# A change to a kernel

A Trainium2 kernel in raw Bass. Each change is traced through the code before it is run; then its result is given, and at the end why.

## The inputs

From the reference program:

~~~python
D_MODEL = 1024
BATCH = 1
SEQ = 256
DEPTH = 2
DEC_BATCH = 8
DEC_SEQ = 1
PAST_LEN = 2048
PAGE_SIZE = 128
F32 = jnp.float32
EPS = 1e-6
CHUNK = 128
N_EVEN = (DEPTH + 1) // 2
N_ODD = DEPTH // 2
D_FF = 2816
SSD_D_INNER = 2 * D_MODEL
SSD_HEAD_DIM = 64
SSD_HEADS = SSD_D_INNER // SSD_HEAD_DIM
SSD_GROUPS = 4
SSD_D_STATE = 128
SSD_CONV = 4
SSD_CONV_CH = SSD_D_INNER + 2 * SSD_GROUPS * SSD_D_STATE
RET_HEADS = 4
RET_QK = D_MODEL
RET_V = 2 * D_MODEL
RET_DK = RET_QK // RET_HEADS
RET_DV = RET_V // RET_HEADS
ROPE_BASE = 10000.0
AB_SIZES = (SSD_D_INNER, SSD_CONV_CH, SSD_HEADS, RET_QK, RET_QK, RET_V, RET_V)
IN_AB = sum(AB_SIZES)
M_HEADS = 4
M_QK = D_MODEL // 2
M_V = D_MODEL
M_DK = M_QK // M_HEADS
M_DV = M_V // M_HEADS
C_SIZES = (M_QK, M_QK, M_V, M_HEADS, M_HEADS, M_V)
IN_C = sum(C_SIZES)
MEM_LEN = 256
X_HEADS = 4
X_HEAD_DIM = D_MODEL // X_HEADS
kernel_name = 'hybrid_ssd_retention_mlstm_macaron_step'
~~~

The reference program's inputs, by name, type and shape:

~~~text
x_prompt: float32 [1, 256, 1024]
x_sample: float32 [8, 1, 1024]
cache_mem_k: float32 [2, 8, 256, 4, 256]
cache_mem_v: float32 [2, 8, 256, 4, 256]
state_conv: float32 [1, 8, 3, 3072]
state_ssm: float32 [1, 8, 32, 64, 128]
state_ret: float32 [1, 8, 4, 256, 512]
state_mlstm_c: float32 [1, 8, 4, 128, 256]
state_mlstm_n: float32 [1, 8, 4, 128]
state_mlstm_m: float32 [1, 8, 4]
mem_prompt: float32 [1, 256, 1024]
norm_ffn1: float32 [2, 1024]
w_ffn1_in: float32 [2, 1024, 5632]
w_ffn1_out: float32 [2, 2816, 1024]
norm_mix: float32 [2, 1024]
w_in_ab: float32 [1, 1024, 11296]
ssd_conv_w: float32 [1, 4, 3072]
ssd_conv_b: float32 [1, 3072]
ssd_dt_bias: float32 [1, 32]
ssd_a_log: float32 [1, 32]
ssd_d: float32 [1, 32]
ssd_norm: float32 [1, 2048]
w_out_ab: float32 [1, 4096, 1024]
w_in_c: float32 [1, 1024, 3080]
mlstm_i_bias: float32 [1, 4]
mlstm_f_bias: float32 [1, 4]
mlstm_norm: float32 [1, 1024]
w_out_c: float32 [1, 1024, 1024]
norm_xattn: float32 [2, 1024]
norm_mem: float32 [2, 1024]
w_xq: float32 [2, 1024, 1024]
w_xkv: float32 [2, 1024, 2048]
w_xo: float32 [2, 1024, 1024]
norm_ffn2: float32 [2, 1024]
w_ffn2_in: float32 [2, 1024, 5632]
w_ffn2_out: float32 [2, 2816, 1024]
norm_final: float32 [1024]
~~~

## The kernel

This version passes the check below. Parts that the changes do not touch are left out, as marked.

~~~python
from contextlib import ExitStack
import numpy as np
import concourse.bass as bass
from concourse import mybir
F32 = mybir.dt.float32
F32R = mybir.dt.float32r
ALU = mybir.AluOpType
ACT = mybir.ActivationFunctionType
AX = mybir.AxisListType.X
P = 128
D = 1024
KD = D // P
NP = 256
NS = 8
T = NP + NS
FF = 2816
KF = FF // P
EPS = 1e-6
SSD_HEADS, SSD_P, SSD_G, SSD_N = 32, 64, 4, 128
SSD_IN = SSD_HEADS * SSD_P
CONV_CH = SSD_IN + 2 * SSD_G * SSD_N
CT = CONV_CH // P
# ... lines 23 to 28 left out
def build(nc, A, O):
    with ExitStack() as ctx:
# ... lines 31 to 33 left out
        def place(name, shape, dt=F32, at=None):
# ... lines 35 to 47 left out
        ones = place("ones", [P, P])
# ... lines 49 to 56 left out
        cols = place("cols", [P, 64])
# ... lines 58 to 72 left out
        REG = top[0]
# ... lines 74 to 80 left out
        bank_free = sem_of("bank_free")
# ... lines 82 to 108 left out
        def link(eng, which, ins):
            count[which] += 1
            ins.then_inc(order[which], 1)
            eng.wait_ge(order[which], count[which])
# ... lines 113 to 119 left out
            def act(S, e): pass
            def dve(S, e): pass
# ... lines 122 to 134 left out
        def behind(make):
# ... lines 136 to 256 left out
            def act(S, e):
                S.both(e, Linear.split_hi, S.eact, "act")
# ... lines 259 to 264 left out
            def dve(S, e):
                S.base = count["lin"]
                S.both(e, Linear.split_lo, S.edve, "dve")
                count["lin"] = S.base + S.per * (S.n // S.cpu)
# ... lines 269 to 300 left out
        def residual(W, n, kt, tiles, parts, rhs, scale, gcol, ready=None, cpu=1, hooks=None, by_token=False, kwise=None, final=None):
# ... lines 302 to 314 left out
            def act(e, l, par, use):
# ... lines 316 to 321 left out
                for t in range(l * tiles, (l + 1) * tiles):
                    nc.scalar.activation(xnh[:, t, :], x[:, t, :], ACT.Copy, scale=g1[:, gcol + t:gcol + t + 1]).then_inc(xh_done, 1)
            def dve(e, l, par, use):
# ... lines 325 to 330 left out
                else:
                    e.scalar_tensor_tensor(out=xs, in0=ps, scalar=scale, in1=xs, op0=ALU.mult, op1=ALU.add).then_inc(bank_free, 1)
# ... lines 333 to 355 left out
        def copy_out(dst, scale=1.0, n=T):
            def dve(e, l, par, use):
                e.tensor_scalar(dst[:, bass.ds(l * 2, 2), :], psum[:, 2 * par:2 * par + 2, 0:n], scale, None,
                                ALU.mult).then_inc(bank_free, 1)
            return dve
        rstd_two = rstd1[:, :, :].to_broadcast([P, 2, T])
        def scaled_out(dst, scale=1.0):
            def dve(e, l, par, use):
                e.scalar_tensor_tensor(out=dst[:, bass.ds(l * 2, 2), :], in0=psum[:, 2 * par:2 * par + 2, 0:T], scalar=scale, in1=rstd_two,
                                       op0=ALU.mult, op1=ALU.mult).then_inc(bank_free, 1)
            return dve
        class Stat(Stage):
# ... lines 368 to 373 left out
            def act(S, e):
                for t in range(S.groups * S.g):
# ... lines 376 to 380 left out
                    if t % S.g == S.g - 1:
                        G = t // S.g
                        e.wait_ge(ss_done, S.q0 + t + 1)
                        nc.scalar.activation(S.out[:, G, 0:S.n], psum[:, SSB, 0:S.n], ACT.Sqrt, scale=1.0 / (S.g * P), bias=eps).then_inc(sd_done, 1)
# ... lines 385 to 394 left out
            def dve(S, e):
                for G in range(S.groups):
                    e.wait_ge(sd_done, S.g0 + G + 1)
                    e.reciprocal(S.out[:, G, 0:S.n], S.out[:, G, 0:S.n]).then_inc(rstd_done, 1)
        class Apply(Stage):
# ... lines 400 to 406 left out
            def scale(S, e, t):
# ... lines 408 to 445 left out
        class XStat(Stage):
# ... lines 447 to 449 left out
            def pe(S, e):
                e.wait_ge(acc_done, S.acc)
                e.matmul(psum[:, 5, 0:T], ones[:, :], acc[:, 0, :], start=True, stop=False)
                e.matmul(psum[:, 5, 0:T], ones[:, :], acc[:, 1, :], start=False, stop=True).then_inc(xss_done, 1)
            def dve(S, e):
                e.wait_ge(xsd_done, S.n)
                e.reciprocal(rstd1[:, 0, :], rstd1[:, 0, :]).then_inc(xrs_done, 1)
                e.wait_ge(xrs_done, S.n)
            def act(S, e):
                e.wait_ge(xss_done, S.n)
                nc.scalar.activation(rstd1[:, 0, :], psum[:, 5, 0:T], ACT.Sqrt, scale=1.0 / D, bias=eps).then_inc(xsd_done, 1)
# ... lines 461 to 489 left out
            def act(S, e): S.run(e, 0)
            def dve(S, e): S.run(e, 1)
        def mv(e, par, out, src, scale=None):
# ... lines 493 to 497 left out
        def turned():
# ... lines 499 to 517 left out
        class Head(Stage):
# ... lines 519 to 524 left out
            def pool(S, e):
                e.memset(cols[:, 62:63], 1.0).then_inc(chunk_done, SLOTS)
                e.memset(cols[:, 63:64], 1.0).then_inc(bank_free, 2)
                e.memset(cols[:, 60:61], 1.0).then_inc(h_ready, 2)
                e.memset(eps, EPS)
                e.memset(ones[:, :], 1.0).then_inc(ones_set, 1)
# ... lines 531 to 555 left out
            def high(S, e, k0):
                for t in (k0, k0 + 1):
                    nc.scalar.activation(xnh[:, t, :], x[:, t, :], ACT.Copy, scale=g1[:, t:t + 1]).then_inc(xh_done, 1)
# ... lines 559 to 563 left out
            def act(S, e):
# ... lines 565 to 596 left out
                nc.scalar.activation(rtok[0:NS, 2:3], rtok[0:NS, 2:3], ACT.Sqrt, scale=1.0 / D, bias=cols[0:NS, 61:62]).then_inc(tok, 1)
# ... lines 598 to 630 left out
            def dve(S, e):
                e.wait_ge(tok, 6)
                link(e, "dve", e.tensor_copy(rstd1[:, 0, :], psum[:, SSB, 0:T]))
        class Gains(Stage):
            def __init__(S):
                S.t = turned()
                stages.append(S)
            def act(S, e):
                S.t(e)
            def dve(S, e):
                S.t(e)
        items = [([(p1[:, :], 112, P, 0)], lambda e, bank, par: mv(e, par, g1[:, 16:112], bank[:, 16:112])),
                 ([(p2[:, :], 120, P, 0)], lambda e, bank, par: mv(e, par, g2[:, :], bank[:, 0:120]))]
        gains_turn = behind(lambda: (Turn(items, ready=lambda e: (e.wait_ge(p_in, 80), e.wait_ge(gains_in, 64))), Gains()))
# ... lines 645 to 648 left out
        class Rows40(Stage):
            def __init__(S, src, dst, tiles, bank0, ready):
                S.src, S.dst, S.n, S.bank0, S.ready = src, dst, tiles // 4, bank0, ready
                S.r0 = tot["rows"]
                tot["rows"] += S.n
            def pe(S, e):
                S.ready(e)
# ... lines 656 to 663 left out
            def act(S, e):
                for j in range(S.n):
                    e.wait_ge(rows_turned, S.r0 + j + 1)
                    nc.scalar.activation(S.dst[0:40, j * 512:(j + 1) * 512], psum[0:40, S.bank0 + j % 2, :], ACT.Copy).then_inc(rows_hi, 1)
            def dve(S, e):
                for j in range(S.n):
                    e.wait_ge(rows_hi, S.r0 + j + 1)
                    d = S.dst[32:40, j * 512:(j + 1) * 512]
                    e.tensor_tensor(d, psum[32:40, S.bank0 + j % 2, :], d.bitcast(F32), ALU.subtract).then_inc(rows_lo, 1)
# ... lines 673 to 677 left out
        def ffn(layer, w_in, w_out, gcol, first=False, final=None, turns={}):
# ... lines 679 to 681 left out
            def act(e, l, par, use):
                e.wait_ge(gate_scaled, l + (q0 + 1))
                nc.scalar.activation(sg[:, par, :], sg[:, par, :], ACT.Silu).then_inc(gate_ready, 1)
# ... lines 685 to 698 left out
                def dve(S, e):
                    for q, n in kept:
                        e.wait_ge(q, n)
            stages.append(Wait())
            after_norm(w_in, KF, two_cols(w_in, 0, FF), stat=(lambda: stages.append(HeadRstd())) if first else None, act=act, dve=dve,
                       mid={1: [HeadSpread()]} if first else {}, hooks={2: gains_turn} if first else {})
# ... lines 705 to 707 left out
            residual(w_out, 2 * KD, KF // 2, 1, by_rows(w_out, KF // 2), (Hh, Hl), 0.5, gcol,
                     ready=at_least(h_ready, f0 + KF // 2 + 2), cpu=2, hooks={0: [HReady()], **turns}, by_token=True, final=final)
# ... lines 710 to 714 left out
            def act(e, l, par, use):
                e.wait_ge(gate_scaled, l + (q0 + 1))
                b = (sg, ht)[par]
                nc.scalar.activation(b[:, :, :], b[:, :, :], func).then_inc(gate_ready, 1)
# ... lines 719 to 732 left out
        def at_least(s, n):
            return lambda e: e.wait_ge(s, n)
# ... lines 735 to 739 left out
        steps_over = []
        hb_moves = []
        def mixer_ab():
            W = A["w_in_ab"][0]
            R0, R1 = REG, REG + CT * T * 4
            R2 = R1 + 32 * T * 4
            xbc = place("xbc", [P, CT, T], at=R0)
            qf = place("qf", [P, 8, T], at=R1)
            kf = place("kf", [P, 8, T], at=R1 + 8 * T * 4)
# ... lines 749 to 755 stand in the diff
            B_tm = place("B_tm", [P, 2, 512], at=R2 + 16384)
            CBm = place("CBm", [P, 4, 384], at=R2 + 20480)
            eb = place("eb", [P, 2, 384], at=R2 + 26624)
            at_ = place("at", [P, 4, 384], at=R2 + 29696)
            XW = 8
            xw = place("xw", [P, XW, 2, P], at=R2 + 26624)
            hst = place("hst", [P, 4, P], at=R2 + 34816)
            scT = place("scT", [P, 7, 32], at=R2 + 36864)
            dtE = place("dtE", [P, 16, 16], at=R2 + 36864 + 896)
            rw = place("rw", [32, 7, T], at=norm_at)
            region_free = evicted()
            conv_in = sem_of("conv_in")
            small_in = sem_of("small_in")
            d_in = sem_of("d_in")
            class Load(Stage):
                def pool(S, e):
                    region_free(e)
                    e.dma_start(crow[:, :], A["state_conv"].rearrange("l b j c -> (l b j) c")).then_inc(conv_in, 16)
                    for c, name in enumerate(("ssd_dt_bias", "ssd_a_log", "ssd_d")):
                        e.dma_start(srow[0:1, 32 * c:32 * c + 32], A[name]).then_inc(small_in, 16)
                    e.wait_ge(consts, CONSTS)
# ... lines 777 to 786 stand in the diff
            conv_seq = sem_of("conv_seq")
            def conv_act(e, l, par, use):
                e.wait_ge(conv_u, l + 1)
                u = (sg, ht)[par]
                nc.scalar.activation(utail[:, 2 * l:2 * l + 2, :], u[:, :, T - 11:T], ACT.Copy)
                for q in range(2):
                    ins = nc.scalar.activation(xbc[:, 2 * l + q:2 * l + q + 1, :], u[:, q:q + 1, :], ACT.Identity,
                                               scale=w_conv(3, l, q), bias=w_conv(4, l, q))
                ins.then_inc(conv_own, 1)
            def conv_taps(e, l, par):
                e.wait_ge(conv_own, l + 1)
# ... lines 798 to 807 left out
            def conv_dve(e, l, par, use):
# ... lines 809 to 812 left out
                nc.vector.memset(cols[:, 59:60], 0.0).then_inc(bank_free, 1)
# ... lines 814 to 818 left out
            tx_turned = sem_of("tx_turned")
            tx_done = sem_of("tx_done")
            class ConvSilu(Stage):
                def __init__(S, l):
                    S.l = l
                def act(S, e):
                    e.wait_ge(conv_seq, 6 * S.l + 6)
                    v = xbc[:, 2 * S.l:2 * S.l + 2, 0:NP]
                    nc.scalar.activation(v, v, ACT.Silu).then_inc(xbc_ready, 1)
            class TurnX(Stage):
                def __init__(S, l):
                    S.l = l
                def pe(S, e):
                    e.wait_ge(xbc_ready, S.l + 1)
                    if S.l:
                        e.wait_ge(tx_done, S.l)
                    for q in range(4):
                        c = (q % 2) * 256 + (q // 2) * P
                        m = e.transpose(psum[:, 4, c:c + P], xbc[:, 2 * S.l + q // 2, (q % 2) * P:(q % 2 + 1) * P], ident[:, :])
                    m.then_inc(tx_turned, 1)
                def act(S, e):
                    l = S.l
# ... lines 841 to 849 stand in the diff
            class SmallNumbers(Stage):
                def pe(S, e):
                    e.wait_ge(small_in, 48)
                    for c in range(2):
                        e.matmul(psum[0:32, 5, c:c + 1], srow[0:1, 32 * c:32 * c + 32], ones[0:1, 0:1], start=True, stop=True)
                    for q in range(2):
                        m = e.matmul(psum[64 * q:64 * q + 64, 5, 2:18], ones[0:1, 0:64], srow[0:1, 64 + q:96:2], start=True, stop=True)
                    m.then_inc(d_in, 1)
                def dve(S, e):
                    e.wait_ge(d_in, 1)
                    e.tensor_copy(cols[0:32, 40:44:2], psum[0:32, 5, 0:2])
                    e.tensor_copy(cols[:, 0:16], psum[:, 5, 2:18]).then_inc(d_in, 1)
                    e.wait_ge(d_in, 2)
            class Select(Stage):
                def dve(S, e):
                    e.tensor_tensor(sel[:, :], ident[0:40, 0:NS], ident[0:40, 32:40], ALU.add).then_inc(sel_done, 1)
# ... lines 866 to 877 stand in the diff
                link(e, "dve", e.tensor_tensor(rw[:, 1, :], psum[0:32, 2 * par, 0:T], rstd1[0:32, 0, :], ALU.mult))
                e.tensor_scalar(rw[:, 0, :], rw[:, 1, :], cols[0:32, 40:41], None, ALU.add).then_inc(bank_free, 1)
            def one_tile(W, c0):
                def parts(dst, i, r):
                    v = dst[:, 0:KD * P].rearrange("p (k n) -> p k n", k=KD)
                    src = W.rearrange("(k p) n -> p k n", p=P)
                    for a, b in ((0, 4), (4, 8)):
                        yield v[:, a:b, :], src[:, a:b, c0:c0 + P]
                return parts
            jh = place("jh", [P, CT, NS], at=norm_at + 7 * T * 4)
            class ConvEnd(Stage):
                def dve(S, e):
                    e.wait_ge(conv_seq, 72)
                    hist_ready(e)
                    v = xbc[:, :, NP:T]
                    for j in range(3):
                        w = g2[:, j * CT:(j + 1) * CT].unsqueeze(2).to_broadcast([P, CT, NS])
                        link(e, "dve", e.tensor_tensor(jh[:, :, :], hist[:, :, j:24:3], w, ALU.mult))
                        e.tensor_tensor(v, v, jh[:, :, :], ALU.add).then_inc(conv_seq, 1)
                        e.wait_ge(conv_seq, 73 + j)
                def act(S, e):
                    e.wait_ge(conv_seq, 75)
                    v = xbc[:, :, NP:T]
                    nc.scalar.activation(v, v, ACT.Silu).then_inc(xbc_ready, 1)
            Linear(W, 1, KD, 1, one_tile(W, 5120), (xnh, xnl), dve=dt_dve, hooks={0: [ConvSilu(10), ConvSilu(11), TurnX(8)] + ut_turn[5]})
            dt_out = evicted()
            rows_done = sem_of("rows_done")
            abs_done = sem_of("abs_done")
            ln_done = sem_of("ln_done")
            exp_a = sem_of("exp_a")
            w_done = sem_of("w_done")
            ncs_done = sem_of("ncs_done")
            class Rows(Stage):
                def pool(S, e):
                    ct_ready(e)
                    store(e, "pool", O[4].rearrange("l o j c -> (l o j) c"), ctok[0:3, :])
                    store(e, "pool", O[5][0, :, 2, :], ctok[3:11, :])
                def dve(S, e):
# ... lines 916 to 921 stand in the diff
                    e.wait_ge(exp_a, 1)
                    link(e, "dve", e.tensor_scalar(rw[:, 3, :], rw[:, 2, :], cols[0:32, 41:42], None, ALU.mult))
                    e.wait_ge(ones_set, 1)
                    for b in range(2):
                        s = slice(b * P, (b + 1) * P)
                        link(e, "dve", e.tensor_tensor_scan(rw[:, 4, s], ones[0:32, :], rw[:, 3, s], 0.0, ALU.mult, ALU.add))
                    c = lambda j: cols[0:32, j:j + 1]
                    link(e, "dve", e.tensor_scalar(rw[:, 5, 0:P], rw[:, 4, 0:P], rw[:, 4, P - 1:P], None, ALU.subtract))
# ... lines 930 to 947 stand in the diff
                    both = psum[:, 2 * par:2 * par + 2, 0:T]
                    go(e.tensor_tensor(sg[:, :, :], both, rot[:, c:c + 1, :].to_broadcast([P, 2, T]), ALU.mult))
                    e.tensor_tensor(ht[:, :, :], both, rot[:, c + 1:c + 2, :].to_broadcast([P, 2, T]), ALU.mult).then_inc(bank_free, 1)
                    e.wait_ge(bank_free, use + 3)
                    go(e.tensor_tensor(dst[:, bass.ds(l * 2, 1), :], sg[:, 0:1, :], ht[:, 1:2, :], ALU.subtract))
                    go(e.tensor_tensor(dst[:, bass.ds(l * 2 + 1, 1), :], ht[:, 0:1, :], sg[:, 1:2, :], ALU.add))
                return dve
            items = []
            srcs = [rw[:, 4, 0:P], rw[:, 4, P:NP], rw[:, 5, 0:P], rw[:, 2, 0:P], rw[:, 2, P:NP], rw[:, 6, 0:P], rw[:, 6, P:NP]]
            items.append(([(v, 32, P, j * 32) for j, v in enumerate(srcs)],
                          lambda e, bank, par: mv(e, par, scT[:, :, :], bank[:, 0:224].rearrange("p (j h) -> p j h", j=7))))
            tm_turn = behind(lambda: Turn(items, ready=at_least(rows_done, 1)))
            sc_ready = turned()
            tm_ready = all_of(sc_ready, at_least(tx_done, 10))
# ... lines 962 to 977 left out
            class SSDRows(Stage):
                def pe(S, e):
                    sc_ready(e)
                    for h in range(32):
                        q, j = h % 2, h // 2
                        m = e.matmul(psum[64 * q:64 * q + 64, 7, j * 16:(j + 1) * 16], ident[0:32, h:h + 1].to_broadcast([32, 64]),
                                     rw[:, 5, P:P + 2 * NS], start=True, stop=True)
                    m.then_inc(dte_done, 1)
                def act(S, e):
                    e.wait_ge(dte_done, 1)
                    nc.scalar.activation(dtE[:, :, :], psum[:, 7, 0:256].rearrange("p (j q) -> p j q", j=16), ACT.Copy).then_inc(dte_ready, 1)
            class SSDStart(Stage):
                def pe(S, e):
                    tm_ready(e)
                    e.wait_ge(xbc_ready, 13)
                    for g in range(4):
                        if g == 3:
                            e.wait_ge(dte_ready, 1)
                        B, C = xbc[:, 16 + g, :], xbc[:, 20 + g, :]
# ... lines 997 to 1004 left out
            class SSDState(Stage):
# ... lines 1006 to 1040 left out
            class RowsThree(Stage):
                def __init__(S, rest):
                    S.rest = rest
                def act(S, e):
                    if not S.rest:
                        e.wait_ge(rows_done, 1)
                        nc.scalar.activation(rw3[0:32, :], rw[:, 4, 0:NP], ACT.Copy).then_inc(three, 1)
                        return
                    e.wait_ge(three, 2)
                    nc.scalar.activation(mid[:, :], rw[:, 3, 0:NP], ACT.Copy).then_inc(three, 1)
                    e.wait_ge(three, 3)
                    nc.scalar.activation(rw3[32:64, :], mid[:, :].bitcast(F32), ACT.Copy).then_inc(three, 1)
                def dve(S, e):
                    if not S.rest:
                        e.wait_ge(three, 1)
                        e.tensor_tensor(rw[:, 3, 0:NP], rw[:, 4, 0:NP], rw3[0:32, :].bitcast(F32), ALU.subtract).then_inc(three, 1)
                        return
                    e.wait_ge(three, 3)
                    e.tensor_tensor(rw3[64:96, :], rw[:, 3, 0:NP], mid[:, :].bitcast(F32), ALU.subtract).then_inc(three, 1)
# ... lines 1060 to 1070 left out
            class SSDSums(Stage):
                def pe(S, e):
                    ssd_sums(e, 0)
            class SSDHeads(Stage):
# ... lines 1075 to 1120 left out
                def act(S, e):
                    if S.s == 0:
                        tm_ready(e)
                    for h in range(HG * S.s, HG * S.s + HG):
# ... lines 1125 to 1127 left out
                        nc.scalar.activation(eb[:, h % 2, P:2 * P], ps[:, P:2 * P], ACT.Exp, scale=-1.0,
                                             bias=scT[:, 2, h:h + 1]).then_inc(bc_free, 1)
                        v = eb[:, h % 2, :].rearrange("p (q n) -> p q n", q=3)[:, 0:3:2, :]
                        nc.scalar.activation(v, v, ACT.Exp, scale=-1.0).then_inc(e_done, 1)
            def ssd_out_pair(e, j):
                e.wait_ge(y_done, 2 * j + 2)
                if j == 0:
                    e.wait_ge(d_in, 2)
                v = xbc[:, j, 0:NP]
# ... lines 1137 to 1145 stand in the diff
            class SSDLast(Stage):
                def dve(S, e):
                    for j in (14, 15):
                        ssd_out_pair(e, j)
            stages.append(SSDLast())
            hb = place("hb", [P, 4, 8, P], at=R2)
            v_tm = place("v_tm", [P, 2, 2048], at=R2 + 16384)
            xdt = place("xdt", [P, 16, NS], at=R2 + 33280)
            ra = place("ra", [P, 2, 384], at=R2 + 33792)
            zs = place("zs", [P, 16, NS], at=R2 + 36864)
            qs = place("qs", [P, 8, NS], at=R2 + 37376)
            gs = place("gs", [P, 16, NS], at=R2 + 37760)
            ks = place("ks", [P, 8, NS], at=R2 + 38784)
            qks = place("qks", [P, 8, NS], at=R2 + 39040)
            qkb = place("qkb", [P, RH, NS], at=R2 + 39296)
# ... lines 1161 to 1165 left out
            bc_rows = Rows40(xbc[:, 16:24, :], BC.rearrange("p q n -> p (q n)"), 8, 4, all_of(qkv_out, at_least(y_out_, 16)))
            bc_rows_ready = tot["rows"]
            items = []
            for t in range(0, 16, 2):
                items.append(([(vf[:, t + q // 2, (q % 2) * P:(q % 2 + 1) * P], P, P, (q % 2) * 256 + (q // 2) * P) for q in range(4)],
                              lambda e, bank, par, t=t: mv(e, par, v_tm[:, :, t * P:(t + 2) * P], bank.rearrange("p (b n) -> p b n", b=2))))
            for h in range(4):
                def ev(e, bank, par, h=h):
                    for b in range(2):
                        ins = mv(e, par, k_tm[:, b, h * 256:(h + 1) * 256], bank[:, b * 256:(b + 1) * 256], scale=tail[:, 2 * h + b:2 * h + b + 1])
                    return ins
                items.append(([(kf[:, 2 * h + q // 2, (q % 2) * P:(q % 2 + 1) * P], P, P, (q % 2) * 256 + (q // 2) * P) for q in range(4)], ev))
            v_turn = behind(lambda: Turn(items[0:4], ready=all_of(qkv_out, at_least(y_out_, 16))))
            v_turn2 = behind(lambda: Turn(items[4:8]))
            k_turn = behind(lambda: Turn(items[8:12]))
            vt_ready = turned()
            hb_in = [sem_of(f"hb_in{i}") for i in range(4)]
            hb_out = [sem_of(f"hb_out{i}") for i in range(4)]
            hb_moves.extend((hb_in, hb_out))
# ... lines 1185 to 1191 left out
            class SampleStart(Stage):
                def dve(S, e):
                    e.wait_ge(dte_ready, 1)
                    e.wait_ge(xbc_ready, 13)
                    link(e, "dve", e.tensor_tensor(xdt[:, :, :], xbc[:, 0:16, NP:T], dtE[:, :, 0:NS], ALU.mult))
# ... lines 1197 to 1199 left out
            class SSDSample(Stage):
# ... lines 1201 to 1214 left out
                def act(S, e):
# ... lines 1216 to 1221 left out
                    for j in range(8):
                        v = hb[:, u % 4, j, :]
                        jj = 8 * (u % 2) + j
                        ins = nc.scalar.activation(v, v, ACT.Copy, scale=dtE[:, jj, NS + b:NS + b + 1])
# ... lines 1226 to 1237 left out
                def dve(S, e):
                    if S.u >= 1:
                        S.update(e, S.u - 1)
                def update(S, e, u):
# ... lines 1242 to 1244 left out
                    for j in range(8):
                        v, n = hb[:, u % 4, j, :], (j // 4) * P
                        ins = e.scalar_tensor_tensor(out=v, in0=psum[:, 5 - u % 2, n:n + P], scalar=xdt[:, 8 * (u % 2) + j, b:b + 1],
# ... lines 1248 to 1259 left out
                def act(S, e):
                    S.keep(e, 2 * NS - 2)
                    S.keep(e, 2 * NS - 1)
                def dve(S, e):
                    S.update(e, 2 * NS - 1)
# ... lines 1265 to 1303 left out
                def act(S, e):
                    n = S.n
                    e.wait_ge(ro_done, n + 1)
                    nc.scalar.activation(vf[:, 2 * n:2 * n + 2, 0:NP], psum[:, 7, :].rearrange("p (q n) -> p q n", q=2), ACT.Copy).then_inc(ro_out, 1)
# ... lines 1308 to 1380 left out
            class RetItem(Stage):
# ... lines 1382 to 1406 left out
                def act(S, e):
# ... lines 1408 to 1412 left out
                    nc.scalar.activation(v, v, ACT.Copy, scale=gam[item(i)[1]]).then_inc(sdec, 1)
                def update(S, e, i):
# ... lines 1415 to 1417 left out
                    for d in range(2):
                        v = sb[:, buf(i), d, :]
                        ins = e.scalar_tensor_tensor(out=v, in0=psum[:, 6 + i % 2, :], scalar=ks[:, 2 * h + d, b:b + 1], in1=v,
                                                     op0=ALU.mult, op1=ALU.add)
                    ins.then_inc(s_new, 1)
                def dve(S, e):
                    if S.i >= 1:
                        S.update(e, S.i - 1)
                    if S.i == N_RET - 1:
                        S.update(e, S.i)
# ... lines 1428 to 1430 left out
            def gated_late(dst, stash, q0, final, ready=None):
                def act(e, l, par, use):
                    e.wait_ge(gate_scaled, l + (q0 + 1))
                    b = (sg, ht)[par]
                    nc.scalar.activation(stash[:, 2 * l:2 * l + 2, :], b[:, :, NP:T], ACT.Silu).then_inc(bank_free, 1)
                    nc.scalar.activation(b[:, :, 0:NP], b[:, :, 0:NP], ACT.Silu).then_inc(gate_ready, 1)
                def mul(e, l, par):
                    e.wait_ge(gate_ready, l + (q0 + 1))
                    d = dst[:, 2 * l:2 * l + 2, 0:NP]
                    ins = e.tensor_tensor(d, d, (sg, ht)[par][:, :, 0:NP], ALU.mult)
# ... lines 1441 to 1451 left out
                    def dve(S, e):
                        mul(e, final - 1, (tot_use0 + final - 1) % 2)
# ... lines 1454 to 1484 left out
            Linear(W, 8, KD, 2, by_cols(W, 0), (xnh, xnl), act=az, dve=dz, mid={c: points[2 * c] for c in range(8)},
                   hooks={c: points[2 * c + 1] for c in range(8)})
# ... lines 1487 to 1505 left out
            class RetOut(Stage):
# ... lines 1507 to 1518 left out
                def dve(S, e):
                    e.wait_ge(rr_turned, 1)
                    e.wait_ge(ret_tail, 1)
                    for q in range(2):
                        v = heads(r8)[:, q:RH:2, :, :]
                        ins = e.tensor_tensor(v, v, psum[:, 4 + 2 * q, 0:P].rearrange("p (h t b) -> p h t b", h=RH, b=NS)[:, q:RH:2, :, :], ALU.add)
                    ins.then_inc(ret_tail, 1)
                def act(S, e):
                    for i in (N_RET - 2, N_RET - 1):
                        RetItem(i).keep(e, i)
                    e.wait_ge(ret_tail, 2)
                    nc.scalar.activation(sqs, r8, ACT.Square).then_inc(ret_tail, 1)
# ... lines 1531 to 1546 left out
                def act(S, e):
                    e.wait_ge(ret_tail, 5)
                    nc.scalar.activation(rss[:, :, :], rss[:, :, :], ACT.Sqrt).then_inc(ret_tail, 1)
                    e.wait_ge(ret_tail, 7)
                    nc.scalar.activation(rh_[:, :, NP:T], r8, ACT.Copy).then_inc(ret_tail, 1)
# ... lines 1552 to 1557 left out
            def r_stat(G):
                return behind(lambda: Stat(vf[:, t4(G), :], 1, 4, rstd_r[:, G:G + 1, :], lambda e, t: e.wait_ge(ro_out, 2 * G + 2) if t == 0 else None, n=NP))
            def r_apply(G):
                stored_h = (lambda e: [e.wait_ge(q, 64) for q in hb_out] and None) if G == 0 else None
                return behind(lambda: Apply(vf[:, t4(G), :], 1, 4, rstd_r[:, G:G + 1, :], None, rh_[:, t4(G), :], rl_[:, t4(G), :], n=NP, wait=stored_h))
# ... lines 1563 to 1591 left out
            Linear(W, 8, KD, 2, by_cols(W, 9248), (xnh, xnl), act=ag, dve=dg, mid={c: ret_at[2 * c] for c in range(8)}, ahead=ahead,
                   hooks={c: ret_at[2 * c + 1] + hook[c] for c in range(8)})
# ... lines 1594 to 1613 left out
            Linear(Wo, KD, 16, 1, one_half(0), (yh, yl), ready=y_split, dve=add_y, mid={c: ret_at[16 + 2 * c] for c in range(8)},
                   hooks={c: ret_at[17 + 2 * c] + hook.get(c, []) for c in range(8)})
            r_split = xn_wait()
            EarlyKeys(0, all_of(at_least(ret_tail, 9), lambda e: [e.wait_ge(q, n) for q, n in zip(s_out, ret_moves)] and None))
            residual(Wo, KD, 16, 1, one_half(1), (rh_, rl_), 1.0, G_X, ready=all_of(r_split, at_least(ret_tail, 9)))
            pending.extend((q, n) for q, n in zip(s_out, ret_moves))
        X = {n: sem_of("x_" + n) for n in ("mem_in", "score", "nmax", "exp", "prob", "pv", "oh", "ol", "qb", "kused", "smax", "sexp", "sprob",
# ... lines 1621 to 1655 left out
        def cross(layer):
            B = type("B", (), xbuf)
# ... lines 1658 to 1670 left out
                def dve(S, e):
                    for q, n in kept:
                        e.wait_ge(q, n)
# ... lines 1674 to 1678 left out
            mem_turn = behind(lambda: Turn([([(B.mtok[:, q % 2, (k + q // 2) * P:(k + q // 2 + 1) * P], P, P, q * P) for q in range(4)],
                lambda e, bank, par, k=k: mv(e, par, B.mT[:, k:k + 2, :], bank.rearrange("p (k n) -> p k n", k=2))) for k in range(0, KD, 2)],
                ready=at_least(X["mem_in"], 16 * (layer + 1))))
# ... lines 1682 to 1684 left out
            mem_apply = behind(lambda: Apply(B.mT, 1, KD, rstdm, G_MEM + 8 * layer, B.mh, B.ml, n=MEM, wait=mt))
# ... lines 1686 to 1734 left out
            k_turn = behind(lambda: Turn([([(B.Kf[:, k0 + q, b * P:(b + 1) * P], P, P, q * P) for q in range(4)],
                lambda e, bank, par, b=b, k0=k0: mv(e, par, B.Kt[:, b, k0 * P:(k0 + 4) * P], bank)) for b in range(2) for k0 in (0, 4)], ready=k_out))
            kt_ready = turned()
            class SampleSoftmax(Stage):
# ... lines 1739 to 1745 left out
                def act(S, e):
                    s_ready(e)
                    e.wait_ge(X["smax"], lc + 1)
                    nc.scalar.activation(B.ps_[:, :], B.ps_[:, :], ACT.Exp, bias=B.sst[:, 1:2], accum_out=B.sst[:, 2:3]).then_inc(X["sexp"], 1)
# ... lines 1750 to 1778 left out
                def dve(S, e):
                    b = S.b
                    e.wait_ge(X["qh"], NS * lc + b + 1)
                    e.tensor_tensor(B.vl[b // 2 % 2][:, b % 2, :, :], B.vc[b // 2 % 2][:, b % 2, :, :], B.vh[:, b % 2, :, :].bitcast(F32),
                                    ALU.subtract).then_inc(X["ql"], 1)
# ... lines 1784 to 1805 left out
                def dve(S, e):
                    e.wait_ge(X["spv"], NS * (lc + 1))
                    e.tensor_copy(B.ost[:, :, :], psum[0:16, 4:6, :]).then_inc(X["ost"], 1)
# ... lines 1809 to 1814 left out
                def act(S, e):
                    e.wait_ge(X["spo"], lc + 1)
                    nc.scalar.activation(B.oh[:, :, NP:T], psum[:, 5, 0:64].rearrange("p (t b) -> p t b", t=KD), ACT.Copy).then_inc(X["soh"], 1)
                def dve(S, e):
                    e.wait_ge(X["soh"], lc + 1)
                    e.tensor_tensor(B.ol[:, :, NP:T], psum[:, 5, 0:64].rearrange("p (t b) -> p t b", t=KD), B.oh[:, :, NP:T].bitcast(F32),
                                    ALU.subtract).then_inc(X["sol"], 1)
# ... lines 1822 to 1836 left out
                def dve(S, e):
                    for u in (2 * S.h, 2 * S.h + 1):
                        e.wait_ge(X["score"], 8 * lc + u + 1)
                        link(e, "dve", e.tensor_reduce(B.st[:, 0, u:u + 1], psum[:, 4 + u % 2, 0:MEM], AX, ALU.max))
                        e.tensor_scalar(B.st[:, 1, u:u + 1], B.st[:, 0, u:u + 1], -XD ** -0.5, None, ALU.mult).then_inc(X["nmax"], 1)
                def act(S, e):
                    for u in (2 * S.h, 2 * S.h + 1):
                        e.wait_ge(X["nmax"], 8 * lc + u + 1)
                        nc.scalar.activation(B.pp[:, u, :], psum[:, 4 + u % 2, 0:MEM], ACT.Exp, scale=XD ** -0.5, bias=B.st[:, 1, u:u + 1],
                                             accum_out=B.st[:, 2, u:u + 1]).then_inc(X["exp"], 1)
# ... lines 1847 to 1855 left out
            def p_turn(h0):
                return behind(lambda: Turn([([(B.pp[:, 2 * h + lb, m * P:(m + 1) * P], P, P, m * 256 + lb * P) for m in range(2) for lb in range(2)],
                    lambda e, bank, par, h=h: mv(e, par, B.pT[:, h, :], bank)) for h in (h0, h0 + 1)], ready=at_least(X["prob"], 8 * lc + 2 * h0 + 4)))
# ... lines 1859 to 1876 left out
                def act(S, e):
                    for i in (2 * S.h, 2 * S.h + 1):
                        e.wait_ge(X["pv"], 8 * lc + i + 1)
                        nc.scalar.activation(B.oh[:, i, 0:NP], psum[:, 6 + i % 2, 0:NP], ACT.Copy).then_inc(X["oh"], 1)
                def dve(S, e):
                    for i in (2 * S.h, 2 * S.h + 1):
                        e.wait_ge(X["oh"], 8 * lc + i + 1)
                        e.tensor_tensor(B.ol[:, i, 0:NP], psum[:, 6 + i % 2, 0:NP], B.oh[:, i, 0:NP].bitcast(F32), ALU.subtract).then_inc(X["ol"], 1)
            SV, SP_, SC = [SampleValues(b) for b in range(NS)], [SplitValues(b) for b in range(NS)], [Scores(h) for h in range(XH)]
            LV = Linear(W, 4, KD, 2, by_cols(W, D), (B.mh, B.ml), dve=v_out, cols=256, turned=True, early=True,
                        mid={0: [units[7]], 1: [SampleSoftmax()] + k_turn + [SP_[0]], 2: [MaskProbs(), SP_[1], Divide(0), SV[0]],
                             3: [SV[2], SP_[3], Divide(2)] + p_turns[0]},
                        hooks={0: [SC[0]] + score_turn + [LaterV(), SC[1]], 1: prob_turn + [SC[2], SC[3]], 2: [SV[1], SP_[2]],
# ... lines 1890 to 1904 left out
        def mixer_c():
# ... lines 1906 to 1957 left out
            class Load(Stage):
                def pool(S, e):
                    region_free(e)
                    with nc.allow_non_contiguous_dma(reason="a few numbers, one on each partition"):
                        e.dma_start(cols[0:4, 44:45], A["mlstm_i_bias"].rearrange("l h -> h l")).then_inc(mtok2, 16)
                        e.dma_start(cols[0:4, 45:46], A["mlstm_f_bias"].rearrange("l h -> h l")).then_inc(mtok2, 16)
# ... lines 1964 to 1976 left out
            def gates(e, l, par, use):
# ... lines 1978 to 1981 left out
                e.tensor_scalar(gr[:, 1, :], gr[:, 3, :], cols[0:4, 45:46], None, ALU.add).then_inc(bank_free, 1)
# ... lines 1983 to 2011 left out
                def act(S, e):
                    need(e, "srow", 1)
                    on(nc.scalar.activation(sm[:, 3:6, :], sm[:, 3:6, :], ACT.Exp), "sexp")
# ... lines 2015 to 2025 left out
                def act(S, e):
                    need(e, "fi", 1)
                    on(nc.scalar.activation(fib[:, :, :], psum[:, 4, 0:96].rearrange("p (h q) -> p h q", h=4), ACT.Copy), "bgd")
            class MaskQ(Stage):
                def dve(S, e):
                    need(e, "bgd", 1)
                    need(e, "qm", 1)
                    on(e.tensor_tensor(qm[:, :, 0:64:9], q[:, :, NP:T], fib[:, :, 0:NS], ALU.mult), "qm")
# ... lines 2034 to 2063 left out
                def act(S, e):
                    h = S.h
                    need(e, "gap", h + 1)
                    on(nc.scalar.activation(ee[:, h, :], ee[:, h, :], ACT.Exp), "exp")
                    on(nc.scalar.activation(den[:, h, :], psum[:, 7, NP:512], ACT.Exp), "ebc")
# ... lines 2069 to 2120 left out
                def act(S, e):
                    need(e, "nt", 1)
                    on(nc.scalar.activation(nrow[:, :], psum[0:32, 4, 0:P], ACT.Copy), "nt")
# ... lines 2124 to 2160 left out
                def act(S, e):
                    e.wait_ge(rows_turned, S.r0 + 1)
                    nc.scalar.activation(vsr[0:40, S.h * 256:(S.h + 1) * 256], psum[0:40, 6, 0:256], ACT.Copy).then_inc(rows_hi, 1)
                def dve(S, e):
                    e.wait_ge(rows_hi, S.r0 + 1)
                    d = vsr[32:40, S.h * 256:(S.h + 1) * 256]
                    e.tensor_tensor(d, psum[32:40, 6, 0:256], d.bitcast(F32), ALU.subtract).then_inc(rows_lo, 1)
# ... lines 2168 to 2207 left out
                def act(S, e):
                    h = S.h
                    need(e, "st", h + 1)
                    on(nc.scalar.activation(cst[:, h, :], psum[:, 4, 0:257], ACT.Copy), "stc")
# ... lines 2212 to 2240 left out
            class Update(Stage):
# ... lines 2242 to 2254 left out
                def dve(S, e):
# ... lines 2256 to 2258 left out
                    for i in range(2):
                        b = 2 * (p % 4) + i
                        c = cb[:, p % NB, i, :]
                        ins = e.scalar_tensor_tensor(out=c, in0=psum[:, 6, i * 256:(i + 1) * 256], scalar=ki[:, h, b:b + 1], in1=c, op0=ALU.mult, op1=ALU.add)
# ... lines 2263 to 2266 left out
                def act(S, e):
                    if S.p:
                        S.keep(e, S.p - 1)
                    if S.p == PAIRS - 1:
                        S.keep(e, S.p)
# ... lines 2272 to 2284 left out
                def dve(S, e):
                    need(e, "cused", PAIRS)
                    for r in (slice(64, 72), slice(96, 104)):
                        ins = e.tensor_copy(rrow[r, :], psum[r, 5, :])
                    on(ins, "tail")
            class ColsOut(Stage):
# ... lines 2291 to 2301 left out
                def dve(S, e):
# ... lines 2303 to 2305 left out
                    for j in range(2):
                        o = vs4[:, j:MH:2, :, :]
                        ins = e.tensor_tensor(o, o, psum[:, 4 + 3 * j, 0:64].rearrange("p (h i b) -> p h i b", h=MH, i=2)[:, j:MH:2, :, :], ALU.add)
                    go(ins)
                    on(e.tensor_tensor(vs4, vs4, by_hi(dn[:, :, :]), ALU.mult), "tail")
                def act(S, e):
                    need(e, "tail", 4)
                    on(nc.scalar.activation(sqs, vs, ACT.Square), "tail")
# ... lines 2314 to 2327 left out
                def act(S, e):
                    need(e, "tail", 7)
                    on(nc.scalar.activation(rss[:, :, :], rss[:, :, :], ACT.Sqrt), "tail")
            class ColsSplit(Stage):
                def dve(S, e):
                    e.wait_ge(gate_ready, q_gate + 4)
                    on(e.tensor_tensor(vs, vs, so[:, :, NP:T], ALU.mult), "tail")
                    need(e, "tail", 10)
                    on(e.tensor_tensor(ol[:, :, NP:T], vs, oh[:, :, NP:T].bitcast(F32), ALU.subtract), "tail")
                def act(S, e):
                    need(e, "tail", 9)
                    on(nc.scalar.activation(oh[:, :, NP:T], vs, ACT.Copy), "tail")
# ... lines 2340 to 2348 left out
            def scale_gate(e, l, par, use):
                e.tensor_tensor(so[:, 2 * l:2 * l + 2, :], psum[:, 2 * par:2 * par + 2, 0:T], rstd_two, ALU.mult).then_inc(gate_scaled, 1)
                e.wait_ge(gate_scaled, l + (q_gate + 1))
                nc.vector.memset(cols[:, 59:60], 0.0).then_inc(bank_free, 1)
            q_gate = tot["gate"]
            tot["gate"] += 4
            turns = behind(lambda: Turn([([(nrow[:, :], 32, P, 0)], lambda e, bank, par: mv(e, par, nT[:, :, :], bank[:, 0:32].rearrange("p (b h) -> p b h", b=NS))),
                                         ([(src, 4, P, j * 4) for j, src in enumerate((gr[:, 5, 0:P], gr[:, 5, P:NP], gr[:, 1, 0:P], gr[:, 1, P:NP]))],
                                          lambda e, bank, par: mv(e, par, gcs[:, :, :], bank[:, 0:16].rearrange("p (j h) -> p j h", j=4)))],
                                        ready=all_of(at_least(n_in, 16), needs("wl", 1))))
# ... lines 2359 to 2376 left out
            for h in range(MH):
                t2 = slice(2 * h, 2 * h + 2)
                splits.append(behind(lambda: Apply(v[:, t2, :], 2, 1, so[:, t2, :], None, oh[:, t2, :], ol[:, t2, :], n=NP, wait=at_least(gate_ready, q_gate + h + 1),
# ... lines 2380 to 2404 left out
            Linear(W, 4, KD, 2, by_cols(W, 2056), (xnh, xnl), act=open_gate, dve=scale_gate, mid={c: slots[8 + 2 * c] for c in range(4)},
                   hooks={c: slots[9 + 2 * c] + ([ColsSplit()] + splits[3] if c == 3 else []) for c in range(4)})
# ... lines 2407 to 2416 left out
        def scale_y(t):
            nc.scalar.activation(yT[:, t, :], x[:, t, :], ACT.Copy, scale=g1[:, G_FIN + t:G_FIN + t + 1]).then_inc(y_scaled, 1)
# ... lines 2419 to 2428 left out
            def act(S, e):
                nc.scalar.activation(cols[:, 58:59], ones[:, 0:1], ACT.Sqrt)
        class LastNorm(Stage):
# ... lines 2432 to 2441 left out
            def dve(S, e):
                e.wait_ge(xss_done, S.n)
                e.tensor_scalar(rstdc[:, 0:2], psum[:, S.bank, 0:2], 1.0 / D, EPS, ALU.mult, ALU.add)
                e.tensor_scalar(rstdc[0:NS, 2:3], psum[0:NS, S.bank, 2:3], 1.0 / D, EPS, ALU.mult, ALU.add).then_inc(y_scaled, 1)
# ... lines 2446 to 2449 left out
            def act(S, e):
                e.wait_ge(y_scaled, KD + 1)
                nc.scalar.activation(rstdc[:, 0:2], rstdc[:, 0:2], ACT.Sqrt)
                nc.scalar.activation(rstdc[0:NS, 2:3], rstdc[0:NS, 2:3], ACT.Sqrt).then_inc(xsd_done, 1)
        class Final(Stage):
# ... lines 2455 to 2457 left out
            def act(S, e):
                e.wait_ge(tp_done, S.t0 + KD)
                e.wait_ge(xrs_done, S.n)
                for half in range(2):
                    nc.scalar.activation(ytok[:, 0, half * 512:(half + 1) * 512], psum[:, y_bank(0, half), :], ACT.Copy, scale=rstdc[:, 0:1]).then_inc(tpa, 1)
                nc.scalar.activation(ystok[:, 0:512], psum[0:NS, y_bank(2, 0), :], ACT.Copy, scale=rstdc[0:NS, 2:3]).then_inc(tpa, 1)
            def dve(S, e):
                e.wait_ge(tp_done, S.t0 + KD)
                for half in range(2):
                    e.tensor_scalar(ytok[:, 1, half * 512:(half + 1) * 512], psum[:, y_bank(1, half), :], rstdc[:, 1:2], None, ALU.mult).then_inc(tpd, 1)
                e.tensor_scalar(ystok[:, 512:1024], psum[0:NS, y_bank(2, 1), :], rstdc[0:NS, 2:3], None, ALU.mult).then_inc(tpd, 1)
# ... lines 2469 to 2546 left out
~~~

## The check

Each version is built for the chip and then run in the instruction-level simulator with its race detector on. The run must end, and the outputs must be finite and agree with the reference within bounds. A version can fail by a data race, a semaphore race, a deadlock, NaN or inf, wrong values, a read of memory that it has not written, or a refusal by the build. The simulator fills memory that was never written with NaN and refuses most reads of bytes that still belong to an earlier tile.

## Change 1, to the kernel above

~~~diff
--- before.py
+++ after.py
@@ -749,7 +749,7 @@
             vf = place("vf", [P, 16, T], at=R1 + 16 * T * 4)
             mask = place("mask", [P, 3 * P], at=R1 + 16 * T * 4)
             hist = place("hist", [P, CT, 24], at=R2 + 33824)
-            crow = place("crow", [24, CONV_CH], at=R2 + 4096)
+            crow = place("crow", [24, CONV_CH], at=R1)
             ctok = place("ctok", [11, CONV_CH], at=R2 + 20480)
             utail = place("utail", [P, CT, 11], at=R2 + 32768)
             x_tm = place("x_tm", [P, 2, SSD_IN], at=R2)
@@ -777,10 +777,6 @@
                     e.dma_start(mask[:, :], A["c_mask"]).then_inc(consts, 16)
                     store(e, "pool", O[5][0, :, 0:2, :], A["state_conv"][0, :, 1:3, :])
             stages.append(Load())
-            hist_turn = behind(lambda: Turn([([(crow[:, t * P:(t + 1) * P], 24, P, (t - t0) * 24) for t in range(t0, t0 + 12)],
-                   lambda e, bank, par, t0=t0: mv(e, par, hist[:, t0:t0 + 12, :], bank[:, 0:288].rearrange("p (t q) -> p t q", t=12)))
-                  for t0 in (0, 12)], ready=at_least(conv_in, 16)))
-            hist_ready = turned()
             w_conv = lambda j, l, q: g2[:, bass.ds(l * 2 + (j * CT + q), 1)]
             conv_u = sem_of("conv_u")
             conv_own = sem_of("conv_own")
@@ -841,9 +837,15 @@
                     e.wait_ge(tx_turned, l + 1)
                     dst = x_tm[:, :, l * 256:(l + 1) * 256] if l < 8 else B_tm[:, :, (l - 8) * 256:(l - 7) * 256]
                     nc.scalar.activation(dst, psum[:, 4, :].rearrange("p (b n) -> p b n", b=2), ACT.Copy).then_inc(tx_done, 1)
-            ut_turn = [behind(lambda: Turn([([(utail[:, t, :], P, 11, (t - t0) * P) for t in range(t0, t0 + 4)],
-                       lambda e, bank, par, t0=t0: mv(e, par, ctok[:, t0 * P:(t0 + 4) * P], bank[0:11, :]))], ready=at_least(conv_own, t0 // 2 + 2)))
-                       for t0 in range(0, CT, 4)]
+            def tail_turn(t0):
+                return behind(lambda: Turn([([(utail[:, t, :], P, 11, (t - t0) * P) for t in range(t0, t0 + 4)],
+                    lambda e, bank, par: mv(e, par, ctok[:, t0 * P:(t0 + 4) * P], bank[0:11, :]))], ready=at_least(conv_own, t0 // 2 + 2)))
+            ut_turn = [tail_turn(t0) for t0 in (0, 4, 8)]
+            hist_turn = behind(lambda: Turn([([(crow[:, t * P:(t + 1) * P], 24, P, (t - t0) * 24) for t in range(t0, t0 + 12)],
+                   lambda e, bank, par, t0=t0: mv(e, par, hist[:, t0:t0 + 12, :], bank[:, 0:288].rearrange("p (t q) -> p t q", t=12)))
+                  for t0 in (0, 12)], ready=at_least(conv_in, 16)))
+            ut_turn.extend([tail_turn(t0) for t0 in (12, 16, 20)])
+            hist_ready = turned()
             ct_ready = turned()
             pick = place("pick", [96, 32], F32R, at=R2 + 38784)
             srow = place("srow", [1, 96], at=R2 + 39168)
@@ -866,12 +868,15 @@
                     e.tensor_tensor(sum2, ident[0:16, 0:8], ident[0:16, 8:16], ALU.add)
                     link(e, "dve", e.tensor_tensor(ones3[:, :], ident[0:96, 0:32], ident[0:96, 32:64], ALU.add))
                     e.tensor_tensor(pick[:, :], ones3[:, :], ident[0:96, 64:96], ALU.add).then_inc(sel_done, 1)
+            class SiluTable(Stage):
+                def act(S, e):
+                    nc.scalar.activation(cols[:, 58:59], ones[:, 0:1], ACT.Silu)
             class RotScale(Stage):
                 def dve(S, e):
                     e.wait_ge(consts, CONSTS)
                     link(e, "dve", e.tensor_tensor(rot[:, :, :], rot[:, :, :], rstd1[:, :, :].to_broadcast([P, 4, T]), ALU.mult))
             L_xbc = after_norm(W, 12, by_cols(W, 2048), straight=True, act=conv_act, dve=conv_dve,
-                               hooks={1: [RotScale(), Select()], **{c: (hist_turn if c == 3 else [SmallNumbers()] if c == 5 else []) + [ConvSilu(c - 2)] + ([TurnX(c - 4)] if c >= 4 else []) + (ut_turn[(c - 3) // 2] if c >= 3 and c % 2 else [])
+                               hooks={1: [SiluTable()], **{c: {5: [SmallNumbers()], 7: [RotScale()], 8: hist_turn}.get(c, []) + [ConvSilu(c - 2)] + ([TurnX(c - 4)] if c >= 4 else []) + (ut_turn[(c - 3) // 2] if c >= 3 and c % 2 else [])
                                                                          for c in range(2, 12)}})
             xbc_out = evicted()
             def dt_dve(e, l, par, use):
@@ -916,6 +921,14 @@
                     dt_out(e)
                     e.scalar_tensor_tensor(out=rw[:, 1, :], in0=rw[:, 0, :], scalar=-1.0, in1=rw[:, 0, :], op0=ALU.mult,
                                            op1=ALU.max).then_inc(abs_done, 1)
+                def act(S, e):
+                    e.wait_ge(d_in, 2)
+                    nc.scalar.activation(cols[0:32, 41:42], cols[0:32, 42:43], ACT.Exp).then_inc(exp_a, 1)
+                    e.wait_ge(abs_done, 1)
+                    link(e, "act", nc.scalar.activation(rw[:, 1, :], rw[:, 1, :], ACT.Exp, scale=-1.0))
+                    nc.scalar.activation(rw[:, 1, :], rw[:, 1, :], ACT.Ln, bias=1.0).then_inc(ln_done, 1)
+            class RowSums(Stage):
+                def dve(S, e):
                     e.wait_ge(ln_done, 1)
                     link(e, "dve", e.scalar_tensor_tensor(out=rw[:, 2, :], in0=rw[:, 0, :], scalar=0.0, in1=rw[:, 1, :],
                                                           op0=ALU.max, op1=ALU.add))
@@ -930,18 +943,15 @@
                     link(e, "dve", e.tensor_tensor(c(43), rw[:, 4, P - 1:P], rw[:, 4, NP - 1:NP], ALU.add))
                     link(e, "dve", e.tensor_scalar(rw[:, 6, 0:P], rw[:, 4, 0:P], c(43), None, ALU.subtract))
                     e.tensor_scalar(rw[:, 6, P:NP], rw[:, 4, P:NP], rw[:, 4, NP - 1:NP], None, ALU.subtract).then_inc(ncs_done, 1)
+                def act(S, e):
+                    e.wait_ge(ncs_done, 1)
+                    nc.scalar.activation(rw[:, 6, 0:NP], rw[:, 6, 0:NP], ACT.Exp).then_inc(w_done, 1)
+                    nc.scalar.activation(rw[:, 5, P + NS:P + 2 * NS], rw[:, 3, NP:T], ACT.Exp, scale=-1.0).then_inc(w_done, 1)
+            class RowFactors(Stage):
+                def dve(S, e):
                     e.wait_ge(w_done, 2)
                     link(e, "dve", e.tensor_tensor(rw[:, 6, 0:NP], rw[:, 6, 0:NP], rw[:, 2, 0:NP], ALU.mult))
                     e.tensor_copy(rw[:, 5, P:P + NS], rw[:, 2, NP:T]).then_inc(rows_done, 1)
-                def act(S, e):
-                    e.wait_ge(d_in, 2)
-                    nc.scalar.activation(cols[0:32, 41:42], cols[0:32, 42:43], ACT.Exp).then_inc(exp_a, 1)
-                    e.wait_ge(abs_done, 1)
-                    link(e, "act", nc.scalar.activation(rw[:, 1, :], rw[:, 1, :], ACT.Exp, scale=-1.0))
-                    nc.scalar.activation(rw[:, 1, :], rw[:, 1, :], ACT.Ln, bias=1.0).then_inc(ln_done, 1)
-                    e.wait_ge(ncs_done, 1)
-                    nc.scalar.activation(rw[:, 6, 0:NP], rw[:, 6, 0:NP], ACT.Exp).then_inc(w_done, 1)
-                    nc.scalar.activation(rw[:, 5, P + NS:P + 2 * NS], rw[:, 3, NP:T], ACT.Exp, scale=-1.0).then_inc(w_done, 1)
             def rotary(dst, c, get):
                 def dve(e, l, par, use):
                     go = get().chain(e, l)
@@ -1137,9 +1147,9 @@
                 e.scalar_tensor_tensor(out=v, in0=v, scalar=dcol[:, j:j + 1], in1=psum[:, 6 + j % 2, 0:NP], op0=ALU.mult,
                                        op1=ALU.add).then_inc(y_out_, 1)
             LQ = Linear(W, 4, KD, 2, by_cols(W, 5152), (xnh, xnl), dve=rotary(qf, 0, lambda: LQ), per=3,
-                        hooks={0: [ConvEnd(), Rows()], 1: [TurnX(9)], 2: tm_turn + [RowsThree(False)], 3: [SSDRows()]})
+                        hooks={0: [ConvEnd(), Rows()], 1: [TurnX(9), RowSums()], 2: [RowFactors()], 3: tm_turn + [RowsThree(False)]})
             LK = Linear(W, 4, KD, 2, by_cols(W, 6176), (xnh, xnl), dve=rotary(kf, 2, lambda: LK), per=3,
-                        hooks={0: [SSDStart()], 1: [RowsThree(True), SSDState(0)], 2: [SSDState(1), SSDState(2)], 3: [SSDState(3), SSDSums()]})
+                        hooks={0: [SSDRows(), SSDStart()], 1: [Select(), RowsThree(True), SSDState(0)], 2: [SSDState(1), SSDState(2)], 3: [SSDState(3), SSDSums()]})
             Linear(W, 8, KD, 2, by_cols(W, 7200), (xnh, xnl), dve=scaled_out(vf), early=True,
                    hooks={s: [SSDHeads(s)] for s in range(8)})
             qkv_out = evicted()
~~~

### Trace

**Step 1, the diff in order.**
- Hunk 1: `crow` moves from R2+4096 to R1.
- Hunk 2: `hist_turn` and `hist_ready` leave their place before the convolution code.
- Hunk 3: the `ut_turn` list becomes `tail_turn(t0)` calls. `hist_turn` is now built between t0=8 and t0=12, and `hist_ready` after all six tails.
- Hunk 4: `SiluTable` is added (ACT, `cols[:, 58:59]`). In L_xbc, RotScale goes from hook 1 to 7, `hist_turn` from 3 to 8, and Select leaves.
- Hunks 5 and 6: `Rows` is cut into Rows, RowSums and RowFactors (rw, `abs_done`, `ln_done`, `exp_a`, `ncs_done`, `w_done`, `rows_done`).
- Hunk 7: in LQ, RowSums is at 1, RowFactors at 2, `tm_turn` and RowsThree(False) at 3. In LK, SSDRows is at 0 before SSDStart, Select at 1.

**Step 2, the bytes of `crow`.** T*4 = 264*4 = 1056. `crow` is [24, 3072] float32, so 12288 bytes per partition, R1 to R1+12288. It covers all of `qf` (R1 to R1+8448) and kf from R1+8448 up to R1+12288. `mask` and `vf` start at R1+16896, clear of it. The old place, R2+4096 to R2+16384, lay inside `x_tm` (R2 to R2+16384). That matters now that TurnX(0) writes `x_tm` at c=4, before the history turn at c=8. With `crow` at R1 the two are disjoint.

**Step 3, may the DMA write R1 when it does?** `region_free(e)` stands first in `Load.pool`, ahead of the `crow` DMA. It is `evicted()`, taken after the preceding projections. If those left operands in this region, their matmuls come before the evictions counted. The body of `evicted` is not printed. `mask` at R1+16896 lies in the same span of the region, and its load also follows that wait on the Pool queue.

**Step 4, who overwrites `crow`, and when?** `qf` is first written by `rotary` in LQ at l=0: `dst[:, bass.ds(l * 2, 1), :]`, by VectorE. The reads are PE transposes at L_xbc hook 8, gated by `at_least(conv_in, 16)`, the full count of that DMA. The `rotary` write follows reads of PSUM results that PE issues later; the Trainium skill (TensorE page) says matmuls complete in program order, and a transpose is a matmul. `ConvEnd.dve`, in LQ hook 0, also has `hist_ready(e)`. Read-before-overwrite holds, and kf comes later still.

**Step 5, turn order.** Does the order in which Turns are built match the order in which they run? Built: tails 0, 4, 8, then two history items, then tails 12, 16, 20. Run: c=3 takes index 0, c=5 index 1, c=7 index 2, c=8 the history, c=9 index 3, c=11 index 4, and the dt Linear hook 0 index 5. The orders agree. The history moved past three single-item turns while being two items itself. It therefore starts at an index three higher, with parity swapped: tails 0, 4, 8 shift by two and keep parity, while the two history items exchange theirs. `mv(e, par, ...)` takes the parity, so either engine can serve either item.

`tail_turn` binds `t0` as a function argument, so the late call of its lambda sees the right value. The history lambda keeps `t0=t0`.

**Step 6, `hist_ready` now waits for more.** It is taken after tail 20, which runs in the dt Linear. `ConvEnd` runs in LQ hook 0, later on every engine. Tail 20 needs `conv_own` 20//2+2 = 12, met by conv_act at l=11 in L_xbc. No cycle. `hist` (R2+33824 to 36128) abuts `utail`'s end at 33824. `hst` at R2+34816 overlaps it, but belongs to SSDState in LK, after ConvEnd's reads.

**Step 7, SiluTable.** It writes `cols[:, 58:59]`, read nowhere in printed lines; the only other printed writer is the late Sqrt preload, on the same engine. `ones` is set by Pool with `ones_set`, and PE has used it for the norm whose results ACT has already waited on. SBUF to SBUF is legal for ACT. Columns 0:16, 40 to 45 and 59 to 63 are untouched.

**Step 8, RotScale at 7.** It multiplies `rot` by `rstd1` in place, with `consts` waited and `link` after. The first reader of `rot` is LQ's rotary on the same engine, behind the link's wait. `rstd1` keeps this norm's value, since dt_dve still needs it later. Closed.

**Step 9, the split of Rows.**
- Hook 0: DVE writes `rw[:, 1]` and raises `abs_done`. ACT raises `exp_a`, waits `abs_done`, does Exp with a link, then Ln with `ln_done`.
- Hook 1: DVE RowSums waits `ln_done`, `exp_a` and `ones_set`, then ends in `ncs_done`. ACT waits `ncs_done` and raises `w_done` twice.
- Hook 2: DVE waits `w_done` 2 and raises `rows_done`.
- Hook 3: PE's `tm_turn` and ACT's RowsThree(False) wait `rows_done` 1.

Every wait has its increment in an earlier stage, or earlier in the same stage on the other engine. Between the pieces DVE runs `rotary`, which writes `sg`, `ht` and `qf`; rw sits at `norm_at`, and printed rw rows already lived across rotary chunks. `rows_done` is still raised once, and the Pool stores remain in Rows.

**Step 10, SSDRows in LK hook 0.** PE waits `sc_ready`, so `tm_turn` at LQ hook 3 is drained before bank 7 is written. ACT copies bank 7 after `dte_done`. SSDStart on PE then waits `dte_ready` at g == 3. ACT reaches SSDRows after RowsThree(False), whose wait `rows_done` is already met. No circle. Bank 7's reuse by the g=3 product, if that is its bank, is behind the wait. `rw[:, 5, P:P+16]` was written by RowSums.act and RowFactors, both before `rows_done`.

**Step 11, Select in LK hook 1.** It writes `sel`, `sum2`, `ones3` and `pick`. Readers must wait `sel_done`, and none may run earlier. SSDRows uses `ident`; the printed SSDStart lines use xbc. `pick` suits the 96 rows of `rw3`, completed by RowsThree(True), which follows Select; SSDSums comes at hook 3. `sel`, with 40 rows, suits Rows40, later still. `pick` (R2+38784 to 38912) starts where `dtE` ends (37760+1024). `ks` overlaps `pick` but belongs to retention. The waits on `sel_done`, the place of `ones3` and lines 997 to 1004 are left out.

**Step 12, weighing.** No printed line yields a fault. The riskiest new access is the `crow` load over `qf` and kf, closed by `region_free(e)` before it and PE order after it. What remains is Select's late move, whose readers are partly unseen. If it failed, an early wait on `sel_done` or an alias of `ones3` would be the likely cause. The forecast is a pass.

Verdict before the run: it passes the check (chance of passing: 85 in 100).

### Result

The version passed the check. It also gave the right result on a Trainium2 chip.

## Why change 1 passed

A near version failed with a data race:

~~~text
RaceCondition: Single-core race (core 0)
WRITE(x_tm_95) without proper synchronization with prior op WRITE(crow_92) that updates conv_in to 16, but this WRITE only waited on conv_in >= 0. The prior op is SDMA packets on SWDGE queue 0 (qPoolDynamic) engines 0,1,2,3,4,5,6,7,8,9,10,11 (#8 on engine 0).
Prior Instruction I-16570 :  PL DMACopy wait:S[bank_free]>=32 out=[dt.float32@crow_92_set:[[3072, 24], [1, 3072]]] in=[dt.float32@in_state_conv_set:[[3072, 24], [1, 3072]]] queue=qPoolDynamic mode=Copy oob_is_err=True cce_op=AluOpType.bypass single_packet=False ant_dge_precooked=False  update:S[conv_in]+=16
[cut]
~~~

From that version to this one:

~~~diff
--- before.py
+++ after.py
@@ -750,5 +750,5 @@
             mask = place("mask", [P, 3 * P], at=R1 + 16 * T * 4)
             hist = place("hist", [P, CT, 24], at=R2 + 33824)
-            crow = place("crow", [24, CONV_CH], at=R2 + 4096)
+            crow = place("crow", [24, CONV_CH], at=R1)
             ctok = place("ctok", [11, CONV_CH], at=R2 + 20480)
             utail = place("utail", [P, CT, 11], at=R2 + 32768)
~~~

The place most easily broken is the memory of `crow`. The change moves `hist_turn`, the reader of `crow`, from hook 3 to hook 8 of `L_xbc`, while `TurnX(c - 4)` still starts at c = 4. `TurnX.act` writes `x_tm[:, :, l * 256:(l + 1) * 256]`, and `x_tm` covers R2 to R2+16384.

With `crow` at R2+4096 its 12288 bytes end at R2+16384, wholly inside `x_tm`. `TurnX` waits on `tx_turned`, not on `conv_in`; the wait on `conv_in` sits in `hist_turn`, now later. The near version's message says exactly this: the write to `x_tm_95` "only waited on conv_in >= 0" against the DMA into `crow_92`. In the kernel before the change, the history turn at hook 3, with `ready=at_least(conv_in, 16)`, came ahead of the first `TurnX` and protected it.

`crow = place("crow", [24, CONV_CH], at=R1)` takes the buffer out of `x_tm`. It then covers R1 to R1+12288, over `qf` and the first 3840 bytes of `kf`, which `rotary` first writes in LQ and LK, after the history turn. `ConvEnd` with `hist_ready(e)` stands in LQ's hook 0.

The deciding rule comes from the code and the message: when a DMA loads one of two buffers that share bytes, an engine's later write to the other must be ordered behind that load, as by a wait on `conv_in` here.

The trace in hindsight. The forecast was right. Step 2 decided it: it placed `crow` inside `x_tm`, saw `TurnX` run from c = 4 and the history turn at c = 8, and found the new place disjoint. Step 4 closed the new overlap with `qf` and `kf`.

Step 3 rested on the unprinted body of `evicted()`, step 5 on the unprinted `behind` and `Turn`, and step 11 on left-out readers of `sel_done`; the alias of `ones3` was left as a guess. The pass settles in the simulator the doubts over Select's late place and the reuse of R1. The message gives `crow` as 24 rows of 3072, as step 2 counted. The separate chip run gave the right result.

To carry over. When a consumer of a loaded buffer is moved later in a kernel with hand-placed memory, list every buffer whose bytes overlap it and check that their first writes after the load still come behind the wait that the consumer used to supply, and behind the consumer's reads at its new place.
